# A change to a kernel

A Trainium2 kernel in Tile for eight cores. Each change is traced through the code before it is run; then its result is given, and at the end why.

## The inputs

From the reference program:

~~~python
D_MODEL = 1024
BATCH = 1
SEQ = 1024
DEPTH = 1
HEAD_DIM = 64
CONV_CH = 256
CONV_WIDTH = 31
N_Q_HEADS = 12
N_KV_HEADS = 4
Q_PER_KV = N_Q_HEADS // N_KV_HEADS
NSA_WIDTH = N_Q_HEADS * HEAD_DIM
MIX_WIDTH = CONV_CH + NSA_WIDTH
KV_WIDTH = N_KV_HEADS * HEAD_DIM
CMP_LEN = 32
CMP_STRIDE = 16
CMP_HIDDEN = 256
SEL_BLOCK = 64
SEL_TOPK = 8
WINDOW = 512
Q_BLOCK = 64
N_BRANCH = 3
FORCED_BONUS = 1000.0
D_FF = -(-8 * D_MODEL // (3 * 256)) * 256
IN_COLS = 2 * CONV_CH + NSA_WIDTH + 6 * KV_WIDTH + N_BRANCH * N_Q_HEADS
EPS = 1e-6
kernel_name = "hymba_conformer_nsa_alibi_trunk"
_drawn_inputs = setup_float32
def setup_float32(seed: int = 0) -> dict:
    key = jax.random.key(0)
    ks = jax.random.split(key, 20)
    f32 = jnp.float32
    def nrm(k, shape, scale):
        return jax.random.normal(k, shape, f32) * scale
    return {
        "x": nrm(ks[0], (BATCH, SEQ, D_MODEL), 1.0),
        "attn_norm": 1.0 + nrm(ks[1], (DEPTH, D_MODEL), 0.05),
        "w_in": nrm(ks[2], (DEPTH, D_MODEL, IN_COLS), D_MODEL ** -0.5),
        "conv_w": nrm(ks[3], (DEPTH, CONV_WIDTH, CONV_CH), CONV_WIDTH ** -0.5),
        "conv_b": nrm(ks[4], (DEPTH, CONV_CH), 0.01),
        "conv_ln_g": 1.0 + nrm(ks[5], (DEPTH, CONV_CH), 0.05),
        "conv_ln_b": nrm(ks[6], (DEPTH, CONV_CH), 0.01),
        "cmp_k_pe": nrm(ks[7], (DEPTH, CMP_LEN, HEAD_DIM), 0.1),
        "cmp_k_w1": nrm(ks[8], (DEPTH, CMP_LEN, HEAD_DIM, CMP_HIDDEN), (CMP_LEN * HEAD_DIM) ** -0.5),
        "cmp_k_w2": nrm(ks[9], (DEPTH, CMP_HIDDEN, HEAD_DIM), CMP_HIDDEN ** -0.5),
        "cmp_v_pe": nrm(ks[10], (DEPTH, CMP_LEN, HEAD_DIM), 0.1),
        "cmp_v_w1": nrm(ks[11], (DEPTH, CMP_LEN, HEAD_DIM, CMP_HIDDEN), (CMP_LEN * HEAD_DIM) ** -0.5),
        "cmp_v_w2": nrm(ks[12], (DEPTH, CMP_HIDDEN, HEAD_DIM), CMP_HIDDEN ** -0.5),
        "w_out": nrm(ks[13], (DEPTH, MIX_WIDTH, D_MODEL), MIX_WIDTH ** -0.5),
        "ffn_norm": 1.0 + nrm(ks[14], (DEPTH, D_MODEL), 0.05),
        "w_gate_up": nrm(ks[15], (DEPTH, D_MODEL, 2 * D_FF), D_MODEL ** -0.5),
        "w_down": nrm(ks[16], (DEPTH, D_FF, D_MODEL), D_FF ** -0.5),
        "final_norm": 1.0 + nrm(ks[17], (D_MODEL,), 0.05),
    }
def setup_float32(seed=0):
    import zlib
    import numpy as np
    out = dict(_drawn_inputs(seed))
    spreads = {}
    factors = {'conv_b': 8.0,
     'conv_ln_g': 2.922,
     'conv_ln_b': 21.595,
     'cmp_k_pe': 38.743,
     'cmp_v_pe': 2.899}
    for name, (base, spread) in spreads.items():
        noise = np.random.default_rng([zlib.crc32(name.encode()), seed]).standard_normal(out[name].shape)
        drawn = base * np.exp(spread * noise) if base else spread * noise
        out[name] = jnp.asarray(drawn.astype(out[name].dtype))
    for name, factor in factors.items():
        out[name] = (out[name] * factor).astype(out[name].dtype)
    return out
def setup_inputs():
    return {k: jnp.asarray(v).astype(jnp.bfloat16) for k, v in setup_float32(0).items()}
~~~

## The kernel

This version passes the check below.

~~~python
import math
import numpy as np
import ml_dtypes
from concourse import mybir
import concourse.bass as bass
from concourse.libnrt import PhysicalAddress, get_dma_mask_from_physical, logical_to_physical_core_id
A = mybir.AluOpType
AF = mybir.ActivationFunctionType
AX = mybir.AxisListType
BF = mybir.dt.bfloat16
F32 = mybir.dt.float32
P = 128
D = 1024
DFF = 2816
NEG = -1e30
G8 = [list(range(8))]
NHC = 22
NCH = 11
def input_shard_spec():
    return {}
def _slopes():
    def p2(m):
        s = 2.0 ** (-8.0 / m)
        return [s ** (i + 1) for i in range(m)]
    return np.asarray(p2(8) + p2(16)[0::2][:4], dtype=np.float32)
def _bf(a):
    return np.ascontiguousarray(np.asarray(a, dtype=np.float32).astype(ml_dtypes.bfloat16))
def _tables():
    sl = _slopes().reshape(4, 3)
    hi = sl.astype(ml_dtypes.bfloat16).astype(np.float32)
    lo = sl - hi
    tq = np.zeros((4, 16, 4, 3, 128), np.float32)
    for r, v in enumerate((hi, lo, hi, lo)):
        tq[:, r] = v[:, None, :, None]
    tq[:, 4] = 1.0
    tk = np.zeros((2, 64, 8, 2, 128), np.float32)
    j = np.arange(128)
    for h in range(2):
        for a in range(8):
            kt = a - 1 + h
            if kt >= 0:
                for b in range(2):
                    tk[h, 2 * kt + b, a, :, b * 64:(b + 1) * 64] = 1.0
            else:
                tk[h, 20, a] = NEG
            tk[h, 16, a] = 128.0 * kt
            tk[h, 17, a] = 128.0 * kt
            tk[h, 18, a] = j
            tk[h, 19, a] = j
    tk = tk[:, :22]
    tkc = np.zeros((64, 64), np.float32)
    tkc[16] = 16.0 * np.arange(64)
    tkc[17] = tkc[16]
    tkc[20, 63] = NEG
    q = np.arange(128)[:, None]
    k = np.arange(128)[None, :]
    caus = np.where(k <= q, 0.0, NEG)
    edge = np.where(k > q, 0.0, NEG)
    t128 = np.zeros((128, 128 + 256 + 256), np.float32)
    t128[:, :128] = np.eye(128)
    t128[:, 128:256] = caus
    t128[:, 256:384] = edge
    t128[:, 384:512] = caus.T
    t128[:, 512:] = edge.T
    th = np.zeros((2, 128, 4 * 64 + 2 * 16), np.float32)
    n = np.arange(64)[None, :]
    jb = np.arange(16)[None, :]
    for h in range(2):
        for i in range(4):
            t = 128 * (h + 2 * i) + np.arange(128)[:, None]
            th[h, :, i * 64:(i + 1) * 64] = np.where((16 * n + 31 <= t) & (n < 63), 0.0, NEG)
            if i >= 2:
                cur = t // 64
                f = np.where((jb == 0) | (jb == cur) | (jb == cur - 1), 1000.0, 0.0)
                f = np.where(jb <= cur, f, NEG)
                th[h, :, 256 + (i - 2) * 16:256 + (i - 1) * 16] = f
    hm = np.ones((8, 32, 1), np.float32)
    hm[0] = 0.0
    return dict(tq=_bf(tq.reshape(4, 16, 1536)), tk=_bf(tk.reshape(2, 22, 2048)), tkc=_bf(tkc),
                t128=_bf(t128), th=_bf(th), hm=hm)
def kernel(tc, ins, outs):
    nc = tc.nc
    out = outs[0]
    T = {k: nc.inline_tensor(v, name="tbl_" + k) for k, v in _tables().items()}
    V, S, PE, SY, GP = nc.vector, nc.scalar, nc.tensor, nc.sync, nc.gpsimd
    a_pid = S.partition_id()
    a_half = a_pid % 2
    v_pid = V.partition_id()
    v_half = v_pid % 2
    x2d = ins["x"][0]
    win = ins["w_in"][0]
    from contextlib import ExitStack
    es = ExitStack()
    with es:
        cst = es.enter_context(tc.sbuf_pool(name="cst", bufs=1))
        ps = es.enter_context(tc.psum_pool(name="ps", bufs=1))
        def s1(shape, dt=F32):
            return ps.tile(shape, dt, name="s1", tag="s1", bufs=2, padded_shape=None)
        def s2(shape, dt=F32):
            return ps.tile(shape, dt, name="s2", tag="s2", bufs=2)
        def cv(shape, dt=F32):
            return ps.tile(shape, dt, name="cv", tag="cv", bufs=1)
        def trp(shape, dt=BF):
            return ps.tile(shape, dt, name="trp", tag="trp", bufs=2)
        def unit(tag, n, name, dt=BF):
            return cst.tile([P, n], dt, name=name, tag=tag)
        def G(i, name):
            return unit(f"G{i}", 4096, name)[:]
        wout = cst.tile([P, 8, 1024], BF, name="wout", tag="wout")
        kaug = cst.tile([P, 8, 2, 128], BF, name="kaug")
        vaug = [cst.tile([P, 8, 65], BF, name=f"vaug{b}") for b in range(2)]
        qa = [cst.tile([P, 4, 3, 128], BF, name=f"qa{b}") for b in range(2)]
        kcaug = cst.tile([P, 64], BF, name="kcaug")
        vc = cst.tile([64, 64], BF, name="vc")
        gates = cst.tile([P, 4, 9], F32, name="gates")
        t128 = cst.tile([P, 640], BF, name="t128")
        th = cst.tile([P, 288], BF, name="th")
        ident = t128[:, 0:128]
        mQ = t128[:, 128:384].rearrange("p (m k) -> p m k", m=2)
        mT = t128[:, 384:640].rearrange("p (m k) -> p m k", m=2)
        xo = cst.tile([P, D], BF, name="xo")
        cola = cst.tile([8, 128], BF, name="cola")
        colsrc = cst.tile([106, 128], BF, name="colsrc")
        gan = cst.tile([P, 8], F32, name="gan")
        cols = cst.tile([P, 106], F32, name="cols")
        mixT = cst.tile([P, 8, 128], BF, name="mixT")
        gfin = cst.tile([P, D], BF, name="gfin")
        hT = cst.tile([P, 8, 160], BF, name="hT")
        hm = cst.tile([32, 1], F32, name="hm")
        cb = cst.tile([1, 256], BF, name="cb")
        onesr = cst.tile([1, 128], BF, name="onesr")
        w2 = cst.tile([P, 2, 2, 64], BF, name="w2")
        rC = cst.tile([P, 2, 8, 64], BF, name="rC")
        sC = unit("rO", 1536, "sC")[:, 0:1024].rearrange("p (s k u) -> p s k u", s=8, k=2)
        def v3(ap, a):
            return ap.rearrange("p (a f) -> p a f", a=a)
        wB = v3(G(0, "wB"), 8)
        def cut(lo, hi, c0, c1):
            return win[lo * 128:hi * 128, c0:c1].rearrange("(k p) f -> p k f", p=P)
        S.dma_start(out=xo[:], in_=x2d[bass.ds(a_pid * 128, 128), :])
        S.dma_start(out=t128[:, 0:128], in_=T["t128"][:, 0:128])
        S.dma_start(out=cola[:], in_=ins["attn_norm"][0].rearrange("(a b) -> a b", b=128))
        for kk in range(2):
            SY.dma_start(out=wB[:, kk * 4:kk * 4 + 4, 0:256], in_=cut(kk * 4, kk * 4 + 4, 1792, 2048))
            SY.dma_start(out=wB[:, kk * 4:kk * 4 + 4, 256:512], in_=cut(kk * 4, kk * 4 + 4, 2304, 2560))
        sy_pid = SY.partition_id()
        sy_half = sy_pid % 2
        sy_g = (sy_pid >> 1).with_bounds(min_val=0, max_val=3)
        wV = v3(G(1, "wV"), 8)
        wA = v3(G(2, "wA"), 8)
        w1 = [G(3 + i, f"w1{i}").rearrange("p (j f) -> p j f", j=16) for i in range(2)]
        wC = v3(G(7, "wC"), 8)
        diag = [G(8 + i, f"diag{i}")[:, 0:31 * 128].rearrange("p (k f) -> p k f", k=31) for i in range(2)]
        wQ = v3(unit("D0", 6144, "wQ")[:], 8)
        sQ = unit("D1", 6144, "sQ")[0:64, 0:3072].rearrange("p (s r u) -> p s r u", s=8, r=3)
        rQ = unit("D2", 6144, "rQ")[0:64, 0:3072].rearrange("p (s r u) -> p s r u", s=8, r=3)
        xhh = G(10, "xhh")
        xw = [xhh[:, 1040:2064].rearrange("p (k f) -> p k f", k=2), xhh[:, 0:1040].rearrange("p (k f) -> p k f", k=2)]
        sV = xhh[:, 2064:3160].rearrange("p (s f) -> p s f", s=8)
        dsc = unit("D3", 2048, "accpcs", F32)
        rV = dsc[:, 768:1536].bitcast(BF)[:, 0:1233].rearrange("p (s f) -> p s f", s=9)
        xh, hh = xhh[0:32, 0:1024], xhh[0:32, 1024:2048]
        wg = cst.tile([P, 8, 36], BF, name="wg")
        p1 = tc.sbuf_pool(name="p1", bufs=1)
        p1p = p1.__enter__()
        ss = cst.tile([P, 2], F32, name="ss")
        zt = cst.tile([P, 128], BF, name="zt")
        V.memset(zt[:], 0.0)
        eps = cst.tile([P, 1], F32, name="eps")
        V.memset(eps[:], 1e-6)
        ones = cst.tile([P, 128], BF, name="ones")
        V.memset(ones[:], 1.0)
        scr = cst.tile([P, 2], F32, name="scr")
        S.activation(scr[:, 0:1], eps[:], AF.Sqrt)
        def warm(n, tl=None, after=None):
            if n:
                wp = tl([P, 4, 128]) if tl else ps.tile([P, 4, 128], F32, name="wp", tag="po", bufs=1)
                for _ in range(n):
                    w_ = PE.matmul(wp[:], zt[:], zt[:].unsqueeze(1).to_broadcast([P, 4, 128]), start=True, stop=True)
                    if after is not None:
                        dep(w_, after, "keep the array clocked while the exchange is under way")
        warm(13)
        GP.memset(ss[:, 1:2], 1.0)
        V.memset(kaug[64:128], 0.0)
        V.memset(kaug[96:98], 1.0)
        GP.memset(qa[0][64:128], 0.0)
        GP.memset(qa[1][64:128], 0.0)
        SY.dma_start(out=xh, in_=x2d[bass.ds((sy_pid * 128 + 992) % 1024, 32), :])
        SY.dma_start(out=hm[:], in_=T["hm"][bass.ds(sy_pid, 1)].rearrange("a p o -> (a p) o"))
        for kk in range(4):
            SY.dma_start(out=wQ[:, kk * 2:kk * 2 + 2], in_=cut(kk * 2, kk * 2 + 2, 512, 1280))
        SY.dma_start(out=kaug[64:86].rearrange("p a b c -> p (a b c)"),
                     in_=T["tk"][bass.ds(sy_half, 1)].rearrange("a p f -> (a p) f"))
        for b in (1, 0):
            SY.dma_start(out=qa[b][80:96].rearrange("p a b c -> p (a b c)"),
                         in_=T["tq"][bass.ds(sy_g, 1)].rearrange("a p f -> (a p) f"))
        gatedA = []
        for kk in range(4):
            gatedA.append(SY.dma_start(out=wA[:, kk * 2:kk * 2 + 2], in_=cut(kk * 2, kk * 2 + 2, 1280, 1792)))
        SY.dma_start(out=t128[:, 128:], in_=T["t128"][:, 128:])
        GP.dma_start(out=colsrc[44:106], in_=ins["conv_w"][0].rearrange("k (c f) -> (k c) f", f=128))
        GP.dma_start(out=colsrc[0:8], in_=ins["ffn_norm"][0].rearrange("(a b) -> a b", b=128))
        GP.dma_start(out=colsrc[8:10], in_=ins["conv_ln_g"][0].rearrange("(a b) -> a b", b=128))
        GP.dma_start(out=colsrc[10:12], in_=ins["conv_ln_b"][0].rearrange("(a b) -> a b", b=128))
        GP.dma_start(out=colsrc[12:28], in_=ins["cmp_k_pe"][0].rearrange("(a l) d -> a (l d)", l=2))
        GP.dma_start(out=colsrc[28:44], in_=ins["cmp_v_pe"][0].rearrange("(a l) d -> a (l d)", l=2))
        gatedV = []
        for kk in range(2):
            gatedV.append(SY.dma_start(out=wV[:, kk * 4:kk * 4 + 4, 0:256], in_=cut(kk * 4, kk * 4 + 4, 2048, 2304)))
            gatedV.append(SY.dma_start(out=wV[:, kk * 4:kk * 4 + 4, 256:512], in_=cut(kk * 4, kk * 4 + 4, 2560, 2816)))
        gatedV.append(SY.dma_start(out=wg[:], in_=cut(0, 8, 2816, 2852)))
        gated = []
        for i, nm in enumerate(("cmp_k_w1", "cmp_v_w1")):
            for kk in range(4):
                gated.append(SY.dma_start(out=w1[i][:, kk * 4:kk * 4 + 4],
                             in_=ins[nm][0][kk * 8:kk * 8 + 8].rearrange("(j two) d h -> (two d) j h", two=2)))
        for i, nm in enumerate(("cmp_k_w2", "cmp_v_w2")):
            SY.dma_start(out=w2[:, i], in_=ins[nm][0].rearrange("(t p) d -> p t d", p=P))
        SY.dma_start(out=th[:], in_=T["th"][bass.ds(sy_half, 1)].rearrange("a p f -> (a p) f"))
        SY.dma_start(out=kcaug[64:128], in_=T["tkc"][:, :])
        SY.dma_start(out=cb[:], in_=ins["conv_b"][:, :])
        gatedC = gated[4:]
        for kk in range(4):
            gatedC.append(SY.dma_start(out=wC[:, kk * 2:kk * 2 + 2], in_=cut(kk * 2, kk * 2 + 2, 0, 512)))
        later = []
        for kk in range(4):
            later.append(SY.dma_start(out=wout[:, 2 * kk:2 * kk + 2],
                                      in_=ins["w_out"][0][kk * 256:(kk + 1) * 256].rearrange("(k p) f -> p k f", p=P)))
        later.append(SY.dma_start(out=gfin[:], in_=ins["final_norm"][None, :].to_broadcast([P, D])))
        def dep(after, before, why):
            tc.add_manual_dep(after.ins, before.ins.name,
                              mybir.DependencyInfo(mybir.DependencyClass.Sync, mybir.DependencyReason.DATA), reason=why)
        for b in range(2):
            GP.memset(vaug[b][:, :, 64:65], 1.0)
        GP.memset(onesr[:], 1.0)
        GP.memset(vc[:], 0.0)
        GP.memset(kcaug[0:64], 0.0)
        I32 = mybir.dt.int32
        def rstd4_newton(dst, var):
            w = cst.tile([P, 4], F32, name="nw")
            a_, t_, b_ = w[:, 0:1], w[:, 1:2], w[:, 2:3]
            V.tensor_scalar(a_, var, 1e-6, None, A.add)
            V.tensor_scalar(t_.bitcast(I32), a_.bitcast(I32), 1, None, A.logical_shift_right)
            V.tensor_scalar(dst.bitcast(I32), t_.bitcast(I32), -1, 0x5F3759DF, A.mult, A.add)
            V.tensor_scalar(b_, a_, 0.25, None, A.mult)
            for sc in (a_, b_):
                V.scalar_tensor_tensor(t_, dst, sc, dst, A.mult, A.mult)
                V.scalar_tensor_tensor(dst, t_, -3.0, dst, A.add, A.mult)
        def rstd_of(dst, ss, n):
            S.activation(dst, ss, AF.Sqrt, scale=1.0 / D, bias=eps[0:n])
            V.reciprocal(dst, dst)
        rs = cst.tile([P, 2], F32, name="rs")
        h = p1p.tile([P, D], BF, name="h")
        sq = p1p.tile([P, D], BF, name="sq")
        S.activation(sq[:], xo[:], AF.Square, accum_out=ss[:, 0:1])
        S.activation(hh, xh, AF.Square, accum_out=ss[0:32, 1:2])
        tp = trp([P, 8])
        PE.transpose(tp[:], cola[:], ident[0:8, 0:8])
        V.tensor_copy(gan[:], tp[:])
        rstd_of(rs[:, 0:1], ss[:, 0:1], P)
        V.tensor_scalar(h[:], xo[:], rs[:, 0:1], None, A.mult)
        def transposed(dst, src, gain):
            for z, tl in enumerate((trp, s1)):
                tp = tl([P, 4, 128], BF)
                for k in range(4):
                    PE.transpose(tp[:, k], src[:, (4 * z + k) * 128:(4 * z + k + 1) * 128], ident)
                V.tensor_tensor(dst[:, 4 * z:4 * z + 4], tp[:],
                                gain[:, 4 * z:4 * z + 4].unsqueeze(2).to_broadcast([P, 4, 128]), A.mult)
        transposed(hT[:, :, 32:160], h, gan)
        warm(3)
        rstd_of(rs[0:32, 1:2], ss[0:32, 1:2], 32)
        V.tensor_scalar(hh, xh, rs[0:32, 1:2], hm[:, 0:1], A.mult, A.mult)
        S.activation(scr[0:32, 1:2], rs[0:32, 1:2], AF.Exp, scale=0.0)
        def halo():
            tp = trp([P, 8, 32])
            for k in range(8):
                PE.transpose(tp[:, k], hh[:, k * 128:(k + 1) * 128], ident[0:32, 0:32])
            V.tensor_tensor(hT[:, :, 0:32], tp[:], gan[:].unsqueeze(2).to_broadcast([P, 8, 32]), A.mult)
        def hTo(k):
            return hT[:, k, 32:160]
        sK = p1p.tile([64, 8, 2, 128], BF, name="sK")
        rK = p1p.tile([64, 9, 2, 128], BF, name="rK")
        GP.memset(rK[:, 0:1], 0.0)
        GP.memset(rV[:, 0:1], 0.0)
        def a2a(dst, src, pat, stream, **kw):
            with tc.collective(replica_groups=G8, shared_outs=[dst], sems=1, stream=stream) as cc:
                (recv,) = cc.sems
                inc = cc.remote_dma_broadcast_einops(dst, src, remote_sem=recv, **{kw.get("kind", "rearrange"): pat})
                cc.wait_inc(recv, inc, acquire=[dst])
        def evac(i, dst, src, scale=None):
            if i == 0:
                return V.tensor_copy(dst, src) if scale is None else V.tensor_scalar(dst, src, scale, None, A.mult)
            return S.copy(dst, src) if scale is None else S.activation(dst, src, AF.Copy, scale=scale)
        pks = [s1([P, 2, 128]) for _ in range(2)]
        for kk in range(2):
            for t in range(2):
                for b in range(2):
                    for k in range(4 * kk, 4 * kk + 4):
                        PE.matmul(pks[t][:, b], wB[:, k, b * 256 + t * 128:b * 256 + (t + 1) * 128], hTo(k),
                                  start=(k == 0 and b == 0), stop=(k == 7 and b == 1))
        for t in range(2):
            for gh in range(2):
                g0 = 4 * t + 2 * gh
                ke = evac(t, sK[:, g0:g0 + 2].rearrange("p h b u -> p h (b u)"),
                          pks[t][gh * 64:(gh + 1) * 64].rearrange("p b u -> p (b u)").unsqueeze(1)
                          .to_broadcast([64, 2, 256]))
        a2a(rK[:, 1:9], sK[:], "R p S b u -> S p R b u", "k")
        sQv = sQ.rearrange("p (g h) r u -> p g h r u", h=2)
        pqs = [s2([P, 3, 128]) for _ in range(2)]
        for kk in range(4):
            for z in range(2):
                for t in range(3):
                    for k in range(2 * kk, 2 * kk + 2):
                        PE.matmul(pqs[z][:, t], wQ[:, k, (3 * z + t) * 128:(3 * z + t + 1) * 128], hTo(k),
                                  start=(k == 0 and t == 0), stop=(k == 7 and t == 2))
        for z in range(2):
            for e in range(6):
                hd = 6 * z + e
                qe = evac(z, sQv[:, hd // 3, :, hd % 3, :],
                          pqs[z][(e % 2) * 64:(e % 2) * 64 + 64, e // 2].unsqueeze(1).to_broadcast([64, 2, 128]), 0.125)
        a2a(rQ, sQ, "R p S r u -> S p R r u", "q")
        mis = unit("D0", 6144, "mis")
        pcT = mis[0:64, 2048:3584].rearrange("p (a f) -> p a f", a=12)
        sO = mis[:, 3584:5120].rearrange("p (s f) -> p s f", s=8)
        halo()
        def align_q(b, e, half):
            src = rQ.rearrange("p (i h) r u -> p i h (r u)", h=2)[:, :, bass.ds(half, 1), :].rearrange("p i h f -> p (i h) f")
            (e.tensor_copy if b else e.copy)(qa[b][0:64].rearrange("p i r u -> p i (r u)"), src)
        V.tensor_copy(kaug[0:64].rearrange("p a b c -> p a (b c)"),
                      rK[:].rearrange("p a b c -> p a (b c)")[:, bass.ds(v_half, 8), :])
        align_q(1, V, v_half)
        tp = trp([P, 106])
        PE.transpose(tp[:], colsrc[:], ident[0:106, 0:106])
        V.tensor_copy(cols[:], tp[:])
        cwh = cst.tile([P, 62], F32, name="cwh")
        V.tensor_scalar(cwh[:], cols[:, 44:106], 0.5, None, A.mult)
        cwv = cwh[:].rearrange("p (k c) -> p c k", c=2)
        pcs2 = [trp([P, 2, 128], F32) for _ in range(2)]
        for kk in range(4):
            for t in range(2):
                for kind in range(2):
                    for k in range(2 * kk, 2 * kk + 2):
                        PE.matmul(pcs2[t][:, kind], wA[:, k, kind * 256 + t * 128:kind * 256 + (t + 1) * 128], hTo(k),
                                  start=(k == 0 and kind == 0), stop=(k == 7 and kind == 1))
        for t in range(2):
            pc = pcs2[t]
            pcv = pc[:].rearrange("p k (u two) -> p (k u) two", two=2)
            for gh in range(2):
                for par in range(2):
                    g0 = 4 * t + 2 * gh
                    ce = evac(1, sC[par * 64:(par + 1) * 64, g0:g0 + 2].rearrange("p h k u -> p h (k u)"),
                              pcv[gh * 64:(gh + 1) * 64, :, par].unsqueeze(1).to_broadcast([64, 2, 128]))
        a2a(rC[:], sC, "R p S k u -> S p k R u", "c")
        for xs, ev_ in ((gatedA, ke), (gatedV, qe), (gated[:4], ce)):
            for x in xs:
                dep(x, ev_, "bulk weights after the exchanges")
        def align_v(b):
            return S.copy(vaug[b][:, :, 0:64], rV[:, bass.ds(a_half, 8), b * 64:(b + 1) * 64])
        align_q(0, S, a_half)
        def align_gates():
            V.tensor_copy(gates[:], rV[:, 1:9, 128:137].rearrange("p (i h) f -> p i h f", h=2)[:, :, bass.ds(v_half, 1), :]
                          .rearrange("p i h f -> p (i h) f"))
            S.activation(gates[:], gates[:], AF.Tanh, scale=0.5)
            V.tensor_scalar(gates[:], gates[:], 0.5, 0.5, A.mult, A.add)
        gv = gates[:].rearrange("p i (r b) -> p i r b", b=3)
        p1.__exit__(None, None, None)
        def build_diags(lo, hi):
            for n_ in range(lo, hi):
                ct, k0 = n_ // 8, n_ % 8 * 4
                kn = min(4, 31 - k0)
                dep(GP.tensor_tensor(diag[ct][:, k0:k0 + kn], ident.unsqueeze(1).to_broadcast([P, kn, 128]),
                                     cwv[:, ct, k0:k0 + kn].unsqueeze(2).to_broadcast([P, kn, 128]), A.mult),
                    ce, "exchanges before the diagonals")
        wgu = [G(c, f"wgu{c}").rearrange("p (k u f) -> p k u f", k=8, u=2) for c in range(NCH)]
        atc = tc.sbuf_pool(name="at", bufs=1, reuse_waits="tile")
        at = atc.__enter__()
        def wgu_load(t, c):
            for u in range(2):
                later.append(SY.dma_start(out=t[:, :, u],
                             in_=ins["w_gate_up"][0][:, u * DFF + c * 256:u * DFF + (c + 1) * 256]
                             .rearrange("(k p) f -> p k f", p=P)))
        def proj_v():
            pg = ps.tile([P, 36], F32, name="pg", tag="po", bufs=1)
            for k in range(8):
                mm = PE.matmul(pg[:], hTo(k), wg[:, k], start=(k == 0), stop=(k == 7))
                if k == 0:
                    dep(mm, first["mm"], "scores of the first unit come first")
            yield
            sVv = sV.rearrange("p (g h) f -> p g h f", h=2)
            S.copy(sVv[:, :, :, 128:137],
                   pg[:].rearrange("p (g f) -> p g f", g=4).unsqueeze(2).to_broadcast([P, 4, 2, 9]))
            for gh in range(2):
                pv_ = s2([P, 2, 2, 64])
                for k in range(8):
                    mm = PE.matmul(pv_[:], hTo(k), wV[:, k].rearrange("p (b g f) -> p g b f", b=2, g=4)[:, 2 * gh:2 * gh + 2],
                              start=(k == 0), stop=(k == 7))
                    if k == 0:
                        dep(mm, first["mm"], "scores of the first unit come first")
                    if k == 3:
                        yield
                yield
                ve = S.copy(sVv[:, gh * 2:gh * 2 + 2, :, 0:128],
                            pv_[:].rearrange("p g b f -> p g (b f)").unsqueeze(2).to_broadcast([P, 2, 2, 128]))
            a2a(rV[:, 1:9], sV, "R p S f -> S p R f", "v")
            for x in gatedC:
                dep(x, ve, "bulk weights after the exchanges")
            build_diags(6, 16)
            yield
        first = {}
        pev = cols[:, 12:44].rearrange("p (k z j) -> p k z j", k=2, z=2)
        for z in range(2):
            dep(GP.tensor_copy(xw[z][:, :, 504 + 8 * z:512 + 8 * z], pev[:, :, z]), ce, "exchange first")
        build_diags(0, 6)
        def load_xw():
            rCf = rC[:].rearrange("p k r u -> p k (r u)")
            V.tensor_copy(xw[0][:, :, 0:504], rCf[:, :, 0:504])
            V.tensor_copy(xw[1][:, :, 0:512], rCf)
        def compress(kind):
            if kind == 0:
                load_xw()
            yield
            pH = s1([P, 2, 64])
            for t in range(2):
                for j in range(16):
                    PE.matmul(pH[:, t], w1[kind][:, j, t * 128:(t + 1) * 128],
                              xw[j // 8][:, kind, j:j + 63 * 8 + 1:8], start=(j == 0), stop=(j == 15))
                    if j == 7:
                        yield
                yield
            hp = at.tile([P, 2, 64], F32, name="hp", tag="hp", bufs=1)
            eh = at.tile([P, 2, 64], F32, name="eh", tag="eh", bufs=1)
            hs = at.tile([P, 2, 64], BF, name="hs", tag="hs", bufs=1)
            V.tensor_copy(hp[:, :, 63:64], pH[:, :, 63:64])
            V.tensor_tensor(hp[:, :, 0:63], pH[:, :, 0:63], hp[:, :, 63:64].to_broadcast([P, 2, 63]), A.add)
            S.activation(eh[:, :, 0:63], hp[:, :, 0:63], AF.Tanh, scale=0.5)
            V.scalar_tensor_tensor(hs[:, :, 0:63], eh[:, :, 0:63], 1.0, hp[:, :, 0:63], A.add, A.mult)
            yield
            pkc = s1([64, 64])
            if kind == 0:
                for t in range(2):
                    PE.matmul(pkc[:, 0:63], w2[:, 0, t], hs[:, t, 0:63], start=(t == 0), stop=(t == 1))
                S.activation(kcaug[0:64, 0:63], pkc[:, 0:63], AF.Copy, scale=0.5)
            else:
                for t in range(2):
                    PE.matmul(pkc[0:63, :], hs[:, t, 0:63], w2[:, 1, t], start=(t == 0), stop=(t == 1))
                S.activation(vc[0:63], pkc[0:63, :], AF.Copy, scale=0.5)
            yield
        yTs = []
        def conv_a():
            yT = at.tile([P, 2, 160], BF, name="yT")
            ev = at.tile([P, 2, 160], F32, name="ev")
            puw = [cv([P, 2, 160]), s2([P, 2, 160])]
            for t in range(4):
                for k in range(8):
                    PE.matmul(puw[t // 2][:, t % 2], wC[:, k, t * 128:(t + 1) * 128], hT[:, k, :],
                              start=(k == 0), stop=(k == 7))
                    if k == 3:
                        yield
                yield
            S.activation(ev[:], puw[1][:], AF.Tanh, scale=0.5)
            V.scalar_tensor_tensor(yT[:], ev[:], 1.0, puw[0][:], A.add, A.mult)
            yield
            yTs.append(yT)
        def conv_b():
            yT = yTs[0]
            pcv_ = cv([P, 256])
            for ct in range(2):
                o_ = pcv_[:, ct * 128:(ct + 1) * 128]
                for k in range(31):
                    PE.matmul(o_, yT[:, ct, 2 + k:130 + k], diag[ct][:, k], start=(k == 0), stop=False)
                    if k % 8 == 7:
                        yield
                PE.matmul(o_, onesr[:], cb[:, ct * 128:(ct + 1) * 128], start=False, stop=True)
            bst = at.tile([P, 6], F32, name="bst")
            mv = at.tile([P, 2], F32, name="mv")
            crs = at.tile([P, 1], F32, name="crs")
            V.bn_stats(bst[:], pcv_[:])
            V.bn_aggr(mv[:], bst[:])
            rstd4_newton(crs[:], mv[:, 1:2])
            yn = at.tile([P, 256], BF, name="yn")
            V.tensor_scalar(yn[:], pcv_[:], mv[:, 0:1], crs[:, 0:1], A.subtract, A.mult)
            yTs.append(yn)
        conv_silu = []
        def conv_c():
            yn = yTs[1]
            tp = trp([P, 2, 128])
            for ct in range(2):
                PE.transpose(tp[:, ct], yn[:, ct * 128:(ct + 1) * 128], ident)
            lnh = at.tile([P, 4], F32, name="lnh")
            V.tensor_scalar(lnh[:, 0:2], cols[:, 8:10], 0.125, None, A.mult)
            V.tensor_scalar(lnh[:, 2:4], cols[:, 10:12], 0.5, None, A.mult)
            yl = at.tile([P, 2, 128], F32, name="yl")
            ye = at.tile([P, 2, 128], F32, name="ye")
            for ct in range(2):
                th_ = S.activation(ye[:, ct], tp[:, ct], AF.Tanh, scale=lnh[:, ct:ct + 1], bias=lnh[:, 2 + ct:3 + ct])
            for ct in range(2):
                S.activation(yl[:, ct], tp[:, ct], AF.Identity, scale=lnh[:, ct:ct + 1], bias=lnh[:, 2 + ct:3 + ct])
            conv_silu.append(lambda: V.scalar_tensor_tensor(mixT[:, 0:2], ye[:], 1.0, yl[:], A.add, A.mult))
            return th_
        acc = dsc[:, 0:768].rearrange("p (i f) -> p i f", i=4)
        pT = {}
        def tiles_of(br, i):
            return list(range(0 if br == 0 else max(0, 2 * i - 3), 2 * i + 2))
        def pass1(br, i):
            tl = tiles_of(br, i)
            nchk = (len(tl) + 3) // 4
            mx = at.tile([P, 3, 2], F32, name="mx", tag="mx", bufs=3)
            for r in range(3):
                for c in range(nchk):
                    sub = tl[c * 4:c * 4 + 4]
                    pt = s1([P, 512])
                    w = len(sub) * 128
                    masks = [(2 * i + 1, 0)] + ([(2 * i - 3, 1)] if br == 1 and 2 * i - 3 >= 0 else [])
                    masks = [(a, m) for a, m in masks if a in sub]
                    mm = PE.matmul(pt[:, 0:w], qa[br][:, i, r], kaug[:, sub[0]:sub[-1] + 1, br],
                                   start=True, stop=(not masks))
                    for mi, (a, m) in enumerate(masks):
                        o0 = (a - sub[0]) * 128
                        PE.matmul(pt[:, o0:o0 + 128], ident, mQ[:, m], start=False, stop=(mi == len(masks) - 1))
                    V.tensor_reduce(mx[:, r, c:c + 1], pt[:, 0:w], AX.X, A.max)
                    first["mm"] = mm
                    yield
            if nchk == 2:
                m1 = at.tile([P, 3], F32, name="m1", tag="m1", bufs=2)
                V.tensor_tensor(m1[:], mx[:, :, 0], mx[:, :, 1], A.max)
                m1 = m1[:]
            else:
                m1 = mx[:, :, 0]
            nm = at.tile([P, 3, 2], BF, name="nm", tag="nm", bufs=3)
            V.tensor_scalar(nm[:, :, 0], m1, -1.0, None, A.mult)
            V.scalar_tensor_tensor(nm[:, :, 1], m1, -1.0, nm[:, :, 0], A.mult, A.subtract)
            yield
            tp = trp([2, 3, 128])
            for r in range(3):
                PE.transpose(tp[:, r], nm[:, r], ident)
            S.copy(qa[br][96:98, i], tp[:])
        def pass2(br, i):
            tl = tiles_of(br, i)
            pt_ = at.tile([P, 8, 384], BF, name="pT", tag="pT", bufs=2)
            pT[(br, i)] = pt_
            for z, a in enumerate(tl):
                m = 0 if a == 2 * i + 1 else (1 if br == 1 and a == 2 * i - 3 else None)
                p2_ = s2([P, 384])
                PE.matmul(p2_[:], kaug[:, a, br], qa[br][:, i].rearrange("p r u -> p (r u)"),
                          start=True, stop=(m is None))
                if m is not None:
                    PE.matmul(p2_[:].rearrange("p (r u) -> p r u", r=3), ident,
                              mT[:, m].unsqueeze(1).to_broadcast([P, 3, 128]), start=False, stop=True)
                S.activation(pt_[:, z], p2_[:], AF.Exp)
                if z % 2:
                    yield
        def gate_bc(i, b):
            return gv[:, i, :, b]
        seen = [0] * 4
        fin = []
        def contribute(i, src, coef, last):
            seen[i] += 1
            bc = coef.unsqueeze(2).to_broadcast([P, 3, 64])
            if seen[i] == 1:
                V.tensor_tensor(acc[:, i].rearrange("p (r f) -> p r f", r=3), src, bc, A.mult)
                return
            tmp = at.tile([P, 192], F32, name="tmpo", tag="tmpo", bufs=2)
            V.tensor_tensor(tmp[:].rearrange("p (r f) -> p r f", r=3), src, bc, A.mult)
            if seen[i] == 2:
                GP.tensor_tensor(acc[:, i], acc[:, i], tmp[:], A.add)
            else:
                fin.append((V if last else GP).tensor_tensor(
                    sO.rearrange("p (i h) f -> p i h f", h=2)[:, i], tmp[:].unsqueeze(1).to_broadcast([P, 2, 192]),
                    acc[:, i].unsqueeze(1).to_broadcast([P, 2, 192]), A.add))
        def pv(br, i):
            tl = tiles_of(br, i)
            pt_ = pT[(br, i)]
            po = s1([P, 3, 65]) if (br, i) == units[-1] else ps.tile([P, 3, 65], F32, name="po", tag="po", bufs=1)
            for r in range(3):
                for z, a in enumerate(tl):
                    PE.matmul(po[:, r], pt_[:, z, r * 128:(r + 1) * 128], vaug[br][:, a],
                              start=(z == 0), stop=(z == len(tl) - 1))
                yield
            cf = at.tile([P, 3], F32, name="cf", tag="cf", bufs=2)
            V.reciprocal(cf[:], po[:, :, 64])
            V.tensor_tensor(cf[:], cf[:], gate_bc(i, 1 if br == 0 else 2), A.mult)
            contribute(i, po[:, :, 0:64], cf[:], (br, i) == units[-1])
        pcbs = []
        aligned = []
        def align_vs():
            align_v(1)
            align_gates()
            last_al = align_v(0)
            aligned.append(last_al)
            for x in later:
                dep(x, last_al, "bulk loads after the first exchanges")
            yield
        def cmp_scores():
            cm = at.tile([P, 12], F32, name="cm")
            scs = []
            for hf in range(2):
                sc = (cv, s2)[hf]([P, 6, 64])
                scs.append(sc)
                for z in range(2):
                    i = hf * 2 + z
                    for r in range(3):
                        PE.matmul(sc[:, z * 3 + r], qa[1][:, i, r], kcaug[:], start=True, stop=False)
                        PE.matmul(sc[:, z * 3 + r], ident, th[:, i * 64:(i + 1) * 64], start=False, stop=True)
                    yield
                V.tensor_reduce(cm[:, hf * 6:hf * 6 + 6], sc[:], AX.X, A.max)
                yield
            V.tensor_scalar(cm[:], cm[:], -1e20, None, A.max)
            yield
            pcs = dsc[:, 768:1536].rearrange("p (a n) -> p a n", n=64)
            for hf in range(2):
                hs_ = slice(hf * 6, hf * 6 + 6)
                V.tensor_tensor(pcs[:, hs_], scs[hf][:], cm[:, hs_].unsqueeze(2).to_broadcast([P, 6, 64]), A.subtract)
                yield
            S.activation(pcs, pcs, AF.Exp)
            cs = at.tile([P, 12], F32, name="cs")
            V.tensor_reduce(cs[:], pcs, AX.X, A.add)
            yield
            V.tensor_scalar(cs[:], cs[:], 1e-30, None, A.max)
            yield
            V.reciprocal(cs[:], cs[:])
            yield
            GP.tensor_tensor(pcs, pcs, cs[:].unsqueeze(2).to_broadcast([P, 12, 64]), A.mult)
            yield
            pcb = at.tile([P, 12, 64], BF, name="pcb")
            GP.tensor_copy(pcb[:], pcs)
            yield
            pv4 = pcs.rearrange("p (i r) n -> p i r n", r=3)
            ph = at.tile([P, 2, 64], F32, name="ph")
            V.tensor_tensor(ph[:], pv4[:, 2:4, 0], pv4[:, 2:4, 1], A.add)
            yield
            V.tensor_tensor(ph[:], ph[:], pv4[:, 2:4, 2], A.add)
            yield
            imp = at.tile([P, 2, 16], F32, name="imp")
            V.tensor_reduce(imp[:], ph[:].rearrange("p i (j e) -> p i j e", e=4), AX.X, A.add)
            yield
            V.tensor_tensor(imp[:, :, 1:16], imp[:, :, 1:16], ph[:, :, 3:60:4], A.add)
            yield
            V.tensor_tensor(imp[:], imp[:], th[:, 256:288].rearrange("p (i j) -> p i j", i=2), A.add)
            yield
            t8 = at.tile([P, 2, 8], F32, name="t8")
            rep = at.tile([P, 2, 16], F32, name="rep")
            sb = at.tile([P, 2, 16], BF, name="sb")
            for i in range(2):
                V.max(t8[:, i], imp[:, i])
                V.match_replace(rep[:, i], t8[:, i], imp[:, i], -3e30)
            V.tensor_tensor(rep[:], rep[:], imp[:], A.is_equal)
            yield
            V.tensor_scalar(sb[:], rep[:], NEG, None, A.mult)
            yield
            tp = trp([16, 2, 128])
            for i in range(2):
                PE.transpose(tp[:, i], sb[:, i], ident)
            for i in range(2):
                V.tensor_copy(qa[0][64:80, 2 + i], tp[:, i].unsqueeze(1).to_broadcast([16, 3, 128]))
            pcbs.append(pcb)
        def cmp_pv():
            pcb = pcbs[0]
            for hf in range(2):
                tp = trp([64, 6, 128])
                for z in range(6):
                    PE.transpose(tp[:, z], pcb[:, hf * 6 + z], ident)
                S.copy(pcT[:, hf * 6:hf * 6 + 6], tp[:])
                yield
            for hf in range(2):
                po = trp([P, 6, 64], F32)
                for z in range(6):
                    PE.matmul(po[:, z], pcT[:, hf * 6 + z], vc[:], start=True, stop=True)
                for z in range(2):
                    contribute(2 * hf + z, po[:, 3 * z:3 * z + 3], gate_bc(2 * hf + z, 0), False)
                yield
        units = [(1, 1), (1, 2), (1, 3), (0, 1), (0, 0), (0, 3), (0, 2), (1, 0)]
        class Fill:
            def __init__(self, g):
                self.g = g
            def step(self):
                if self.g is not None:
                    try:
                        next(self.g)
                    except StopIteration:
                        self.g = None
            def drain(self):
                while self.g is not None:
                    self.step()
        NB = 7
        for c in range(NB):
            wgu_load(wgu[c], c)
        def chain(*fs):
            for f in fs:
                yield from f()
        def weave(fill, nf, *gens):
            gens = [g for g in gens if g[0] is not None]
            rnd = 0
            while gens:
                for g in list(gens):
                    if rnd < g[1]:
                        continue
                    try:
                        next(g[0])
                    except StopIteration:
                        gens.remove(g)
                for _ in range(nf):
                    fill.step()
                rnd += 1
        U = len(units)
        fc, fv = Fill(chain(proj_v, lambda: compress(0), align_vs, cmp_scores, lambda: compress(1), conv_a)), None
        weave(fc, 0, (pass1(*units[0]), 0))
        weave(fc, 0, (pass1(*units[1]), 0))
        for _ in range(6):
            fc.step()
        for ui in range(U + 1):
            if ui == 1:
                while not aligned:
                    fc.step()
            if ui == 3:
                while not pcbs:
                    fc.step()
            if ui == 6:
                fc.drain()
            weave(fc, 2 if ui < 3 else 1,
                  (pass1(*units[ui + 2]) if ui + 2 < U else None, 0),
                  (pass2(*units[ui]) if ui < U else None, 0),
                  (pv(*units[ui - 1]) if ui >= 1 else None, 0),
                  (cmp_pv() if ui == 6 else None, 2))
        Fill(conv_b()).drain()
        rO = unit("rO", 1536, "rO")[:].rearrange("p (s f) -> p s f", s=8)
        a2a(rO, sO, "R p S f -> S p R f", "o")
        conv_tanh = conv_c()
        atc.__exit__(None, None, None)
        later.clear()
        for c in range(NB, NCH):
            wgu_load(wgu[c], c)
        wdt = []
        for c, n in ((0, 6), (1, 6), (2, 6), (3, 4)):
            wd = v3(unit(f"D{c}", n * 1024, f"wd{c}")[:], n)
            for z in range(n):
                wdt.append(wd[:, z])
            for z in range(0, n, 2):
                later.append(SY.dma_start(out=wd[:, z:z + 2],
                             in_=ins["w_down"][0][(c * 6 + z) * 128:(c * 6 + z + 2) * 128, :]
                             .rearrange("(k p) f -> p k f", p=P)))
        at = es.enter_context(tc.sbuf_pool(name="ff", bufs=1, reuse_waits="tile"))
        oc = at.tile([P, 4, 192], BF, name="oc")
        ocp = V.tensor_copy(oc[:], rO.rearrange("p (g h) f -> p g h f", h=2)[:, :, bass.ds(v_half, 1), :]
                      .rearrange("p g h f -> p (g h) f"))
        for x in later:
            dep(x, ocp, "rest of the weights after the exchange")
        ocf = oc[:].rearrange("p g f -> p (g f)")
        x2 = at.tile([P, D], F32, name="x2")
        sq2 = at.tile([P, D], BF, name="sq2")
        fs = at.tile([P, 7], F32, name="fs")
        frs = at.tile([P, 2], F32, name="frs")
        def rstd2(dst, s0, s1_):
            a_ = at.tile([P, 1], F32, name="sa", tag="sa", bufs=2)
            V.tensor_scalar(a_[:], s0, 1.0 / D, 1e-6, A.mult, A.add)
            S.activation(dst, s1_, AF.Sqrt, scale=1.0 / D, bias=a_[:])
            V.reciprocal(dst, dst)
        def preload_sqrt():
            dep(S.activation(fs[:, 4:5], eps[:], AF.Sqrt), conv_tanh, "one change of function table")
        preload_sqrt()
        x2b = at.tile([P, D], BF, name="x2b")
        rsb = at.tile([P, 128], F32, name="rsb")
        pxs = [s2([P, 512]), s2([P, 512])]
        warm(11, s1, fin[-1])
        for z, tl in enumerate((trp, s1)):
            tp = tl([P, 3, 128], BF)
            for t in range(3):
                PE.transpose(tp[:, t], ocf[:, (3 * z + t) * 128:(3 * z + t + 1) * 128], ident)
            evac(0, mixT[:, 2 + 3 * z:5 + 3 * z], tp[:])
        h2T = at.tile([P, 8, 128], BF, name="h2T")
        conv_silu[0]()
        def w_out(f, ks):
            for k in ks:
                PE.matmul(pxs[f][:], mixT[:, k], wout[:, k, f * 512:(f + 1) * 512], start=(k == 2), stop=(k == 1))
        w_out(0, (2, 3, 4, 5, 6, 7))
        w_out(1, (2, 3))
        w_out(0, (0, 1))
        w_out(1, (4, 5, 6, 7, 0, 1))
        for f in range(2):
            fl = slice(f * 512, (f + 1) * 512)
            V.tensor_tensor(x2b[:, fl], pxs[f][:], xo[:, fl], A.add)
            S.activation(sq2[:, fl], x2b[:, fl], AF.Square, accum_out=fs[:, f:f + 1])
            if f == 0:
                def half(z):
                    tp = trp([P, 4, 128])
                    for k in range(4):
                        PE.transpose(tp[:, k], x2b[:, (4 * z + k) * 128:(4 * z + k + 1) * 128], ident)
                    V.tensor_tensor(h2T[:, 4 * z:4 * z + 4], tp[:],
                                    cols[:, 4 * z:4 * z + 4].unsqueeze(2).to_broadcast([P, 4, 128]), A.mult)
                half(0)
        half(1)
        rstd2(frs[:, 0:1], fs[:, 0:1], fs[:, 1:2])
        for f in range(2):
            fl = slice(f * 512, (f + 1) * 512)
            V.tensor_tensor(x2[:, fl], pxs[f][:], xo[:, fl], A.add)
        dg = at.tile([P, 2, 128], BF, name="dg")
        V.tensor_scalar(dg[:, 0], ident, frs[:, 0:1], None, A.mult)
        V.scalar_tensor_tensor(dg[:, 1], ident, frs[:, 0:1], dg[:, 0], A.mult, A.subtract)
        def rstd_rows():
            rb = ps.tile([P, 128], F32, name="rb", tag="po", bufs=1)
            for z in range(2):
                PE.matmul(rb[:], ones[:], dg[:, z], start=(z == 0), stop=(z == 1))
            S.copy(rsb[:], rb[:])
        act = at.tile([P, NHC, 128], BF, name="act")
        for c in range(NCH):
            pgu = s1([P, 2, 2, 128])
            for k0, kn in (((0, 4), (4, 4)) if c == 0 else ((0, 8),)):
                for u in range(2):
                    for z in range(2):
                        for k in range(k0, k0 + kn):
                            PE.matmul(pgu[:, u, z], wgu[c][:, k, u, z * 128:(z + 1) * 128], h2T[:, k],
                                      start=(k == 0 and (c > 0 or u + z == 0)),
                                      stop=(k == 7 and (c > 0 or u + z == 2)))
            if c == 0:
                rstd_rows()
            gg = at.tile([P, 4, 128], F32, name="gg", tag="gg", bufs=2)
            V.tensor_tensor(gg[:], pgu[:].rearrange("p u z t -> p (u z) t"),
                            rsb[:].unsqueeze(1).to_broadcast([P, 4, 128]), A.mult)
            S.activation(gg[:, 0:2], gg[:, 0:2], AF.Silu)
            V.tensor_tensor(act[:, 2 * c:2 * c + 2], gg[:, 2:4], gg[:, 0:2], A.mult)
        preload_src = gg
        S.activation(fs[:, 4:5], preload_src[:, 0, 0:1], AF.Sqrt, scale=0.0, bias=eps[:])
        x3 = at.tile([P, D], F32, name="x3")
        yo = x2b
        for gi, (c0, c1) in enumerate(((0, 512), (512, 768), (768, 1024))):
            fl = slice(c0, c1)
            pd = (s2, s2, cv)[gi]([P, c1 - c0])
            for k in range(NHC):
                PE.matmul(pd[:], act[:, k], wdt[k][:, fl], start=(k == 0), stop=(k == NHC - 1))
            V.tensor_tensor(x3[:, fl], pd[:], x2[:, fl], A.add)
            S.activation(sq2[:, fl], x3[:, fl], AF.Square, accum_out=fs[:, (2, 3, 5)[gi]:(2, 3, 5)[gi] + 1])
            if gi < 2:
                GP.tensor_tensor(x3[:, fl], x3[:, fl], gfin[:, fl], A.mult)
        V.tensor_tensor(fs[:, 6:7], fs[:, 2:3], fs[:, 3:4], A.add)
        rstd2(frs[:, 1:2], fs[:, 6:7], fs[:, 5:6])
        S.activation(yo[:, 256:512], x3[:, 256:512], AF.Copy, scale=frs[:, 1:2])
        for q in (0, 2):
            ql = slice(q * 256, (q + 1) * 256)
            V.tensor_scalar(yo[:, ql], x3[:, ql], frs[:, 1:2], None, A.mult)
        V.scalar_tensor_tensor(yo[:, 768:], x3[:, 768:], frs[:, 1:2], gfin[:, 768:], A.mult, A.mult)
        rY = wout
        rYq = [wout[:].rearrange("p k f -> p (k f)")[:, q * 2048:(q + 1) * 2048].rearrange("p (r f) -> p r f", r=8)
               for q in range(4)]
        NQ = 8
        qls = [slice(q * 256, (q + 1) * 256) for q in range(4)]
        chunks = [(rYq[q][64 * z:64 * z + 64], yo[64 * z:64 * z + 64, qls[q]], slice(64 * z, 64 * z + 64), qls[q])
                  for q in range(4) for z in range(2)]
        for q, ql in enumerate(qls):
            (SY if q % 2 == 0 else S).dma_start(out=out[0, 0:128, ql], in_=yo[:, ql])
        with tc.collective(replica_groups=G8, shared_outs=[rY[:]], sems=NQ, stream="y") as cc:
            recv = list(cc.sems)
            for arm in tc.SwitchCoreId([mybir.EngineType.Pool, mybir.EngineType.SP, mybir.EngineType.Activation]):
                me = arm.logical % 8
                node = arm.node_id_4
                def mask_of(r):
                    return get_dma_mask_from_physical(logical_to_physical_core_id(arm.logical - me + r, node),
                                                      logical_to_physical_core_id(arm.logical - me, node))
                if me == 0:
                    cc.wait_entry_barrier(synchronizes=[rY[:]])
                    for n_, (dst, _, _, _) in enumerate(chunks):
                        cc.wait_inc(recv[n_], sum(mask_of(r).bit_count() for r in range(1, 8)), acquire=[dst])
                    for n_, (dst, _, rows, ql) in enumerate(chunks):
                        (SY if n_ % 2 == 0 else S).dma_start(
                            out=out[0, 128:1024, ql].rearrange("(r p) f -> p r f", p=P)[rows], in_=dst[:, 1:8])
                else:
                    root = PhysicalAddress.from_phys(logical_to_physical_core_id(arm.logical - me, node), node_id=node)
                    for n_, (dst, src, _, _) in enumerate(chunks):
                        cc.remote_dma(dst[:, me], src, remote_sem=recv[n_], dma_engine_mask=mask_of(me),
                                      pid=root.pnc, routing_id=root.rid)
~~~

## The check

Each version is built for the chip and then run in the instruction-level simulator with its race detector on. The run must end, and the outputs must be finite and agree with the reference within bounds. A version can fail by a data race, a semaphore race, a deadlock, NaN or inf, wrong values, a read of memory that it has not written, or a refusal by the build. The simulator fills memory that was never written with NaN and refuses most reads of bytes that still belong to an earlier tile. Tile gives a tile its slot at its first write; tiles of one tag take their slots in the order in which the code first writes them, while other ready work may be reordered; a deadlock over slots is found when the kernel is built.

## Change 1, to the kernel above

~~~diff
--- before.py
+++ after.py
@@ -765,9 +765,10 @@
             tp = tl([P, 3, 128], BF)
             for t in range(3):
                 PE.transpose(tp[:, t], ocf[:, (3 * z + t) * 128:(3 * z + t + 1) * 128], ident)
+            if z == 0:
+                dep(conv_silu[0](), ocp, "the exchanged rows first")
             evac(0, mixT[:, 2 + 3 * z:5 + 3 * z], tp[:])
         h2T = at.tile([P, 8, 128], BF, name="h2T")
-        conv_silu[0]()
         def w_out(f, ks):
             for k in ks:
                 PE.matmul(pxs[f][:], mixT[:, k], wout[:, k, f * 512:(f + 1) * 512], start=(k == 2), stop=(k == 1))
~~~

### Trace

1. The hunk has two parts.
 - Inside `for z, tl in enumerate((trp, s1))`, at `z == 0`, it adds `dep(conv_silu[0](), ocp, "the exchanged rows first")` between the transposes and the `evac`. It touches `mixT[:, 0:2]`, `ye`, `yl` and one manual edge on the Vector engine.
 - It removes the bare `conv_silu[0]()` after `h2T`. No pool tag, shape, bank or named semaphore is added.

2. Does the call run exactly once, and does it yield something `dep` can use? The list gets one entry, `conv_silu.append(lambda: V.scalar_tensor_tensor(mixT[:, 0:2], ye[:], 1.0, yl[:], A.add, A.mult))`. The lambda returns the call's result. The first trip (z=0) calls it and the second (z=1) does not, so there is one call. `dep` reads `after.ins` and `before.ins.name`; `ocp = V.tensor_copy(...)` is bound before the loop. Other Vector and GpSimd calls serve the same way (`ve`, `ke`, `fin[-1]`). The operands are unchanged: float32 `ye` and `yl`, bf16 `mixT`, all SBUF. This closes.

3. Do the w_out matmuls still get their data? `w_out(0, (0, 1))` and `w_out(1, (4, 5, 6, 7, 0, 1))` read `mixT[:, 0]` and `mixT[:, 1]`. They are traced after the loop, hence after the moved write. The evacuations write `mixT[:, 2:5]` at z=0 and `mixT[:, 5:8]` at z=1. With columns 0:2 that makes all 8, without overlap. The read-after-write edge is still derived from the accesses.

4. Can a PSUM slot close a loop? `trp` has two slots, `s1` two. The moved op reads no PSUM. conv_c's `trp` tile is read by the Tanh and Identity activations, all issued in `conv_c` before this point. The z=0 `trp` tile is written by three transposes and freed by its `evac`, whose data does not come from the moved op. `s1` carries `warm(11, s1, fin[-1])`, which waits on the last contribution, not on conv_silu. This closes.

5. Does `ocp` itself depend on the moved op by data? `ocp` reads `rO`, received through `a2a(rO, sO, ..., "o")`. `sO` is filled by `contribute`. None of these reads `mixT`, `ye` or `yl`. conv_c traces after the exchange and is not its source. No cycle exists through data.

6. Does `ocp` depend on it through memory reuse? `oc` is the first tile of pool "ff", opened after `atc.__exit__`, and `ye` and `yl` belong to the closed pool "at". If `oc` lay over `ye` or `yl`, `ocp` would wait for their last reader, which is now made to wait for `ocp`: a deadlock. The positions decide.
 - Slots laid out in creation order give, in "at": `mx` 96, `nm` 96, `m1` 64, `pT` 2 x 6144 = 12288, together 12544 bytes.
 - Then come `hp`, `eh`, `hs` (1280), `cf` and `tmpo` (1600), the cmp_scores tiles (2560), `yT` and `ev` (1920), and conv_b's tiles (608). This reaches about 20512.
 - `lnh` adds 32, so `yl` takes 20544 to 21568 and `ye` 21568 to 22592.
 - In "ff", `oc` is `[P, 4, 192]` bf16: 0 to 1536, over `mx`, `nm`, `m1` and the start of `pT`.

 Those old tiles are finished by the units' passes, which the exchange needs anyway. The pool asks for `reuse_waits="tile"`, so the wait is for the overlapped tiles. The allocator's layout is not printed; creation order is assumed, and on it no cycle forms.

7. Which "ff" tiles then lie over `yl` and `ye`? `x2`, `sq2`, `fs`, `frs`, `x2b`, `rsb`, `h2T`, `sa`, `dg` and `act` end near 18560. `gg` runs to about 22656 and `x3` follows. `gg` is first written in the FFN loop, after w_out has consumed `mixT[:, 0:2]`. Its wait on conv_silu points forward, so the order agrees.

8. Is a same-engine Sync edge troublesome? Both ops are Vector ops, with `ocp` traced first and the moved op later, so the wait finds an earlier increment on one in-order queue. The Trainium skill describes the Vector queue as strict FIFO. `preload_sqrt` sets another edge of this form, from one Scalar op to another.

9. Could later neighbours stall? The following `evac` reads `tp` from transposes of `ocf`, which already need `ocp`. The added edge therefore holds the Vector queue no longer than the evacuation itself is held. `ye` and `yl` come from conv_c on Scalar, with no dependence on `oc`.

10. Weighing: no access loses its order, and the values are the same. The riskiest new thing is the edge from `ocp` to the last reader of `ye` and `yl`, since `oc` reuses the closed pool. `oc` falling at that pool's start, with `reuse_waits="tile"`, closes it on the likely layout. A pass is forecast, with a slot deadlock as the remaining risk.

Verdict before the run: it passes the check (chance of passing: 77 in 100).

### Result

The version deadlocked.

~~~text
concourse.bass_interp.DeadlockException: Deadlock detected!
Core 0, ins I-1363, BassTilePoolBoundary (release boundary of pool at) from kernel.py::728 deadlocked waiting for instruction I-1417, InstTensorScalarPtr from kernel.py::498 to complete in instruction I-1363
Core 0, ins I-1363, BassTilePoolBoundary (release boundary of pool at) from kernel.py::728 deadlocked waiting for instruction I-6897, BassTileRelease from test.py::544 to start in instruction I-1363
Core 0, ins I-1363, BassTilePoolBoundary (release boundary of pool at) from kernel.py::728 deadlocked waiting for instruction I-6898, BassTileRelease from test.py::544 to start in instruction I-1363
Core 0, ins I-1364, InstDMACopy from kernel.py::379 deadlocked waiting for instruction I-1391, InstTensorCopy from kernel.py::743 to complete in instruction I-1364
Core 0, ins I-1365, InstDMACopy from kernel.py::379 deadlocked waiting for instruction I-1391, InstTensorCopy from kernel.py::743 to complete in instruction I-1365
~~~

## Trying a fix

The message has the release boundary of pool `at` (I-1363, line 728, likely `atc.__exit__`) waiting for I-1417, the `scalar_tensor_tensor` of line 498, and for two tile releases, likely those of `ye` and `yl`. The loads I-1364 and I-1365 wait for I-1391, the `ocp` copy of line 743. The added `dep` makes I-1417 wait for I-1391. I-1391 writes `oc` in pool `ff`, which takes over the space of `at`, so it likely waits for the boundary: a cycle, even if `oc` misses `ye` and `yl`. A repair can let `at` close without I-1417. The operands can move to storage that outlives `at`: `dsc` uses float32 columns 0:768 and 768:1536, leaving 1536:2048, exactly the 512 needed. This keeps the early call and its edge.

~~~diff
--- before.py
+++ after.py
@@ -490,11 +490,11 @@
             V.tensor_scalar(lnh[:, 0:2], cols[:, 8:10], 0.125, None, A.mult)
             V.tensor_scalar(lnh[:, 2:4], cols[:, 10:12], 0.5, None, A.mult)
-            yl = at.tile([P, 2, 128], F32, name="yl")
-            ye = at.tile([P, 2, 128], F32, name="ye")
+            yl = dsc[:, 1536:1792].rearrange("p (c t) -> p c t", c=2)
+            ye = dsc[:, 1792:2048].rearrange("p (c t) -> p c t", c=2)
             for ct in range(2):
                 th_ = S.activation(ye[:, ct], tp[:, ct], AF.Tanh, scale=lnh[:, ct:ct + 1], bias=lnh[:, 2 + ct:3 + ct])
             for ct in range(2):
                 S.activation(yl[:, ct], tp[:, ct], AF.Identity, scale=lnh[:, ct:ct + 1], bias=lnh[:, 2 + ct:3 + ct])
-            conv_silu.append(lambda: V.scalar_tensor_tensor(mixT[:, 0:2], ye[:], 1.0, yl[:], A.add, A.mult))
+            conv_silu.append(lambda: V.scalar_tensor_tensor(mixT[:, 0:2], ye, 1.0, yl, A.add, A.mult))
             return th_
         acc = dsc[:, 0:768].rearrange("p (i f) -> p i f", i=4)
~~~

With no tile of `at` read by the moved operation, the boundary can complete, then `ocp`, then the operation. The new risk is tag D3: `wd3` takes the slot of `dsc`, so its loads must now wait for the operation. They already wait for `ocp`, and `ocp` needs none of them. Loads traced before late readers of the old tile already occur with `wgu[1]` over `wV`. No SBUF is added. A pass is expected, with a hidden scheduling cycle the main doubt. Chance of passing: 85 in 100.

The patched version passed the check.

The pass confirms that the early call and its edge to `ocp` can stand once `ye` and `yl` leave pool `at`; the patched version was not run on a chip. It does not show whether `ocp` waited for the boundary itself or for a reused slot. The patch cures the fault. It gives up some freedom: the `wd3` loads now also wait for the moved operation, which reads `dsc`. Dropping only the added edge is another place to mend; it was not tried.

## Why change 1 failed

The rule comes from the message: the boundary that releases a pool waits for the last readers of that pool's tiles. The pass with the edge kept and only the storage moved bears out that `ocp` waits for memory of `at`, at the boundary or at a reused slot. Before the change the same late read of `ye` and `yl` existed, but it waited on nothing from `ff`.

On a chip. The build stops while the instructions are being ordered, so no program exists and nothing reaches a chip.

The trace in hindsight. Step 6 went wrong. It posed the right question, whether `ocp` depends on the moved op through memory reuse, then closed it with "The pool asks for `reuse_waits="tile"`, so the wait is for the overlapped tiles". That meaning, and the creation-order layout, were assumed. The layout sums recount correctly (`yl` from 20544, `ye` to 22592, `oc` 0 to 1536, `gg` to 22656), but they are disjoint only on that assumed layout, and the version deadlocked all the same.

The printed order gave the warning: `conv_silu.append(lambda: ...)` leaves a reader of `at` tiles pending after `atc.__exit__(None, None, None)`.

Step 7's "the order agrees" rests on the same unproved rule. Step 9 asked whether `ye` and `yl` depend on `oc`; the dangerous direction was `oc` waiting for their release. Step 8's "the wait finds an earlier increment", and step 9's claim that the edge holds the Vector queue no longer than the evacuation is held, both take for granted that `ocp` can run before the moved operation, which is what fails here. Step 5 holds for data only. Step 2 names the wrong engine for two of its examples: `ve` comes from `S.copy`, and `ke` last comes from `evac(1, ...)`, also `S.copy`, so both are Scalar calls; its finding that `dep` can use the returned call stands. Step 10 kept a slot deadlock as the remaining risk but ranked it below a pass.

To carry over. When a manual edge makes a late reader of a closed pool's tiles wait for an instruction that writes the pool opened next, check whether that write waits for the closed pool's release; do not clear it by computed offsets unless the release rule and the layout are known.
